# A change to a kernel

A Trainium2 kernel in Tile. Each change is traced through the code before it is run; then its result is given, and at the end why.

## The inputs

From the reference program:

~~~python
D_MODEL = 1024
BATCH = 1
SEQ = 256
DEPTH = 2
CTX_LEN = 256
GRID_W = 64
EPS = 1e-6
A_HEADS = 4
A_QK = 128
A_V = 256
A_WIDTH = A_HEADS * A_V
A_CHUNK = 64
F_BIAS_LO = 3.0
F_BIAS_HI = 6.0
B_HEADS = 8
B_QK = 64
B_V = 128
B_WIDTH = B_HEADS * B_V
B_QBLOCK = 128
ROPE_AXIS_DIM = B_QK // 2
ROPE_THETA = 10000.0
C_GROUPS = 4
C_GROUP_DIM = 256
C_WIDTH = C_GROUPS * C_GROUP_DIM
N_BRANCH = 3
COL_SIZES = (
    A_HEADS * A_QK, A_HEADS * A_QK, A_WIDTH, 4 * A_HEADS, A_WIDTH, A_WIDTH,
    B_HEADS * 2 * B_QK, B_HEADS * 2 * B_QK, B_WIDTH, B_WIDTH,
    C_WIDTH, C_WIDTH,
    N_BRANCH * D_MODEL,
)
D_IN = 2 * A_HEADS * A_QK + 3 * A_WIDTH + 4 * A_HEADS + 4 * B_HEADS * B_QK + 2 * B_WIDTH + 2 * C_WIDTH + N_BRANCH * D_MODEL
kernel_name = "hybrid_mlstm_diffattn_fourier_prefix_block"
_drawn_inputs = setup_inputs
def setup_inputs(seed: int = 0) -> dict:
    key = jax.random.key(seed)
    ks = jax.random.split(key, 24)
    f32 = jnp.float32
    nrm = lambda k, shape, s: jax.random.normal(k, shape, f32) * s
    f_base = jnp.linspace(F_BIAS_LO, F_BIAS_HI, A_HEADS, dtype=f32)
    zeros_h = jnp.zeros((A_HEADS,), f32)
    b_if = jnp.concatenate([zeros_h, f_base, zeros_h, f_base])[None, :] + nrm(ks[8], (DEPTH, 4 * A_HEADS), 0.1)
    return {
        "x": nrm(ks[0], (BATCH, SEQ, D_MODEL), 1.0),
        "c": nrm(ks[1], (BATCH, D_MODEL), 1.0),
        "ctx": nrm(ks[2], (BATCH, CTX_LEN, D_MODEL), 1.0),
        "c_ctx": nrm(ks[3], (D_MODEL,), 1.0),
        "norm_w": 1.0 + nrm(ks[4], (DEPTH, D_MODEL), 0.02),
        "w_ada": nrm(ks[5], (DEPTH, D_MODEL, 3 * D_MODEL), 0.5 * D_MODEL ** -0.5),
        "b_ada": nrm(ks[6], (DEPTH, 3 * D_MODEL), 0.02),
        "w_in": nrm(ks[7], (DEPTH, D_MODEL, D_IN), D_MODEL ** -0.5),
        "b_if": b_if,
        "a_norm_w": 1.0 + nrm(ks[9], (DEPTH, A_WIDTH), 0.02),
        "q_norm_w": 1.0 + nrm(ks[10], (DEPTH, B_QK), 0.02),
        "k_norm_w": 1.0 + nrm(ks[11], (DEPTH, B_QK), 0.02),
        "lambda_q1": nrm(ks[12], (DEPTH, B_QK), 0.1),
        "lambda_k1": nrm(ks[13], (DEPTH, B_QK), 0.1),
        "lambda_q2": nrm(ks[14], (DEPTH, B_QK), 0.1),
        "lambda_k2": nrm(ks[15], (DEPTH, B_QK), 0.1),
        "subln_w": 1.0 + nrm(ks[16], (DEPTH, B_V), 0.02),
        "w_a_out": nrm(ks[17], (DEPTH, A_WIDTH, D_MODEL), A_WIDTH ** -0.5),
        "w_b_out": nrm(ks[18], (DEPTH, B_WIDTH, D_MODEL), B_WIDTH ** -0.5),
        "w_c_out": nrm(ks[19], (DEPTH, C_WIDTH, D_MODEL), C_WIDTH ** -0.5),
        "w_out": nrm(ks[20], (DEPTH, D_MODEL, D_MODEL), D_MODEL ** -0.5),
    }
def setup_inputs(seed=0):
    import zlib
    import numpy as np
    out = dict(_drawn_inputs(seed))
    spreads = {}
    factors = {'norm_w': 8.0,
     'b_ada': 2.995,
     'a_norm_w': 8.0,
     'q_norm_w': 8.0,
     'k_norm_w': 8.0,
     'lambda_q1': 8.0,
     'lambda_k1': 6.671,
     'lambda_q2': 6.597,
     'lambda_k2': 8.0,
     'subln_w': 8.0}
    for name, (base, spread) in spreads.items():
        noise = np.random.default_rng([zlib.crc32(name.encode()), seed]).standard_normal(out[name].shape)
        drawn = base * np.exp(spread * noise) if base else spread * noise
        out[name] = jnp.asarray(drawn.astype(out[name].dtype))
    for name, factor in factors.items():
        out[name] = (out[name] * factor).astype(out[name].dtype)
    return out
~~~

## The kernel

This version passes the check below. Parts that the changes do not touch are left out, as marked.

~~~python
import math
from contextlib import ExitStack
import numpy as np
import concourse.bass as bass
import concourse.tile as tile
from concourse import mybir
from concourse._compat import with_exitstack
F32 = mybir.dt.float32
F32R = mybir.dt.float32r
ACTF = mybir.ActivationFunctionType
ALU = mybir.AluOpType
AX = mybir.AxisListType
# ... lines 13 to 15 left out
EPS = 1e-6
DEPTH = 2
KT = 8
O_AQ, O_AK, O_AV, O_AG, O_AO, O_AZ = 0, 512, 1024, 2048, 2064, 3088
# ... lines 20 to 26 stand in the diff
BACKLOG = 1500.0
SIDE_NS = 800.0
S_ORDER = ((0, 1, 2, 3), (1, 0, 3, 2))
def a_parts(d, stream):
# ... lines 31 to 34 left out
def shape_constants():
    n = np.arange(256)
    m = np.arange(129)
    ang = 2.0 * np.pi * ((n[:, None] * m[None, :]) % 256) / 256.0
    dft1 = np.concatenate([np.cos(ang), np.sin(ang)], axis=1).astype(np.float32)
    ang2 = 2.0 * np.pi * ((n[:, None] * n[None, :]) % 256) / 256.0
    dft2 = (np.concatenate([np.cos(ang2), np.sin(ang2)], axis=1) / 512.0).astype(np.float32)
    rows = 256 // 64
    row = np.repeat(np.arange(rows, dtype=np.float32), 64)
    col = np.tile(np.arange(64, dtype=np.float32), rows)
    inv = (np.float32(10000.0) ** (-np.arange(0, 32, 2, dtype=np.float32) / np.float32(32))).astype(np.float32)
    ar = (row[:, None] * inv).astype(np.float32)
    ac = (col[:, None] * inv).astype(np.float32)
    cr, sr, cc, sc = np.cos(ar), np.sin(ar), np.cos(ac), np.sin(ac)
    rope = np.concatenate([cr, cr, cc, cc, -sr, sr, -sc, sc], axis=1).astype(np.float32)
    s = np.arange(128)[:, None]
    t = np.arange(128)[None, :]
    misc = np.zeros((128, 512 + 2 + 256), np.float32)
# ... lines 53 to 61 left out
class Paced:
    def __init__(self, engine, clocks, key, fixed, per):
        self.engine, self.clocks, self.key, self.fixed, self.per = engine, clocks, key, fixed, per
    def __getattr__(self, name):
        f = getattr(self.engine, name)
        def call(*a, **k):
            n = 0
            for v in list(a) + list(k.values()):
                if hasattr(v, "shape"):
                    n = max(n, int(np.prod(v.shape[1:])))
            c = self.clocks
# ... lines 73 to 76 left out
def hybrid_kernel(ctx: ExitStack, tc: tile.TileContext, t):
    nc = tc.nc
    x_in, ctx_in, out = t["x"], t["ctx"], t["out"]
    clocks = {"pe": 0.0, "dve": 0.0, "act": 0.0}
    vector = Paced(nc.vector, clocks, "dve", 75, 1.04)
    scalar = Paced(nc.scalar, clocks, "act", 190, 0.83)
    const = ctx.enter_context(tc.tile_pool(name="const", bufs=1))
    wp = ctx.enter_context(tc.tile_pool(name="wp", bufs=1))
    gp = ctx.enter_context(tc.tile_pool(name="gp", bufs=1))
    sp = ctx.enter_context(tc.tile_pool(name="sp", bufs=1))
# ... lines 87 to 92 stand in the diff
        uid[0] += 1
        return f"{s}_{uid[0]}"
    def ctile(shape, dt, tag):
# ... lines 96 to 109 stand in the diff
        n = int(np.prod(b.shape[1:]))
        clocks["pe"] += max(n * 0.4167, 100) * (4 if b.dtype == F32 else 1)
        nc.tensor.matmul(out=o, lhsT=a, rhs=b, start=start, stop=stop)
    def transpose(o, a, idn):
        clocks["pe"] += 120
        nc.tensor.transpose(o, a, idn)
# ... lines 116 to 124 stand in the diff
    mask = misc[:, 0:256].rearrange("p (d b) -> p d b", d=2)
    ident = misc[:, 256:384]
    sel = misc[:, 512:514]
    selb = misc[:, 514:770].rearrange("p (j b) -> p j b", j=2)
# ... lines 129 to 135 left out
    def load_x(i):
        xt[i] = gen([128, 1024], F32, "xt")
        src = ctx_in if i < 2 else x_in
        r0 = 128 * (i % 2)
        nc.sync.dma_start(out=xt[i], in_=src[0, r0:r0 + 128, :])
# ... lines 141 to 166 left out
    p0 = ps_side()
# ... lines 168 to 170 left out
    scalar.activation(out=th, in_=pcol[:, 0:16], func=ACTF.Tanh, scale=0.5)
    th2 = ctile([128, 16], F32, "th2")
    vector.scalar_tensor_tensor(th2, th, 1.0, pcol[:, 0:16], op0=ALU.add, op1=ALU.mult)
    for j in range(2):
        vector.tensor_scalar(sct[:, :, j:j + 1], th2[:, 8 * j:8 * j + 8].unsqueeze(2), 0.5, None, op0=ALU.mult)
    nwcol = pcol[:, 16:32].rearrange("p (l k) -> p l k", l=2)
    awcol = ctile([128, 16], F32, "awcol")
    vector.tensor_scalar(awcol, pcol[:, 32:48], 0.25, None, op0=ALU.mult)
    slcol = ctile([128, 2], F32, "slcol")
    lam_init = [0.8 - 0.6 * math.exp(-0.3 * l) for l in range(DEPTH)]
    for l in range(DEPTH):
        vector.tensor_scalar(slcol[:, l:l + 1], pcol[:, 48 + l:49 + l], 0.5 * (1.0 - lam_init[l]), None, op0=ALU.mult)
# ... lines 183 to 193 stand in the diff
        vector.tensor_reduce(ls, pr, axis=AX.X, op=ALU.add)
        scalar.activation(out=ls, in_=ls, func=ACTF.Exp)
# ... lines 196 to 204 stand in the diff
            wv = wb.rearrange("p (a h f) -> p a h f", a=2, h=2)
            rv = ropet[:, :, 64:128].rearrange("p t (a h f) -> p t a h f", a=2, h=2)
            sv = sw.rearrange("p t (a h f) -> p t a h f", a=2, h=2)
            for tt in range(2):
# ... lines 209 to 221 stand in the diff
        nc.gpsimd.dma_start(out=brow[0:1, :], in_=t["b_ada"][l:l + 1, 512 * piece:512 * (piece + 1)])
        raws = []
        for q in range(4):
            r = gen([128, 2, 512], F32, "adaw")
# ... lines 226 to 229 left out
    def ada_mm(rows, dst):
        raws, brow = rows
        ps = ps_side()
        for k in range(KT):
            g = k % 4
            mm(ps[32 * g:32 * g + 32, :], sct[:, k, :], raws[k // 2][:, k % 2, :], k < 4, k >= 4 and g > 0)
        mm(ps[0:32, :], bsel, brow, False, True)
        scalar.copy(dst, ps)
    abt = {}
    def ada_cols(l, piece, rows, pc):
        for b in range(4):
            blk = 4 * piece + b
            mm(pc[:, 2 * blk:2 * blk + 2], rows[:, 128 * b:128 * (b + 1)], sel, True, True)
    def ada_finish(l, pc):
        ab = small([128, 2, 8, 2], "ab", 2)
        pv = pc[:, 0:32].rearrange("p (w k j) -> p w k j", w=2, j=2)
        vector.tensor_copy(ab[:, 1], pv[:, 0])
        vector.scalar_tensor_tensor(ab[:, 0], pv[:, 1], 1.0, nwcol[:, l, :].unsqueeze(2).to_broadcast([128, 8, 2]),
                                       op0=ALU.add, op1=ALU.mult)
        abt[l] = ab
    def ada_gen(l, pieces):
        acc = small([128, 32], "adac", 1)
        for p in pieces:
# ... lines 253 to 257 left out
            pc = ps_side()
# ... lines 259 to 270 left out
    def gate_bc(l, c0, stm):
        gb = small([128, 256], "gb", 2)
        ps = ps_side()
        mm(ps[:, 0:256], selb[:, stm, :], grow[l][:, c0:c0 + 256], True, True)
        scalar.copy(gb, ps[:, 0:256])
# ... lines 276 to 278 left out
    def norm_stats(xtile):
        junk = gen([128, 1024], F32, "junk")
        ss = small([128, 1], "nss", 4)
        scalar.activation(out=junk, in_=xtile, func=ACTF.Square, accum_out=ss)
        rstd_of(ss, D, [128, 1])
        vector.tensor_scalar(junk, xtile, ss, None, op0=ALU.mult)
        return junk
    def norm_apply(l, i, src, base):
        ab = abt[l]
        st = 0 if i < 2 else 1
        tmp = gen([128, 4, 128], F32, "ntmp")
        for k in range(4):
            kk = base + k
            if k == 0:
                scalar.activation(out=tmp[:, k, :], in_=src[:, k, :], func=ACTF.Identity,
                                     scale=ab[:, 0, kk, st:st + 1], bias=ab[:, 1, kk, st:st + 1])
            else:
                vector.tensor_scalar(tmp[:, k, :], src[:, k, :], ab[:, 0, kk, st:st + 1], ab[:, 1, kk, st:st + 1],
# ... lines 297 to 302 left out
        ps = ps_side()
# ... lines 304 to 311 left out
        r = wp.tile([128, 4, 256], F32, tag="raw", name=nm("raw"), bufs=RAWB)
# ... lines 313 to 324 left out
    def prefetch(i, held):
        while emitted["split"] < min(i + WB - held, len(plan)):
            while emitted["raw"] < min(emitted["split"] + RAWB, len(plan)):
                emit_raw(emitted["raw"])
                emitted["raw"] += 1
            emit_split(emitted["split"])
            emitted["split"] += 1
    cursor = [0]
    def next_piece(held=0):
# ... lines 334 to 374 left out
    def tm_chunk(lhs, tiles, evac, by_pair=False, between=None):
        pairs = [tiles[i:i + 2] for i in range(0, len(tiles), 2)]
        outs = [None] * len(pairs)
        w = {}
        if by_pair:
            w = {p: next_piece(p) for p in range(2)}
            todo = [(p, a) for a in range(len(pairs)) for p in range(2)]
        else:
            todo = [(p, a) for p in range(2) for a in range(len(pairs))]
        for q, (p, a) in enumerate(todo):
# ... lines 385 to 389 left out
            pr = pairs[a]
            if outs[a] is None:
                outs[a] = ps_main().rearrange("p (t f) -> p t f", t=2)
            for b, i in enumerate(pr):
# ... lines 394 to 400 left out
    def after(ns):
        return clocks["pe"] + ns
    def ready(ns=300):
        return max(clocks.values()) + ns
# ... lines 405 to 414 left out
    def tick():
        pe0 = clocks["pe"]
        for rec in list(side[:ACTIVE]):
            while not rec["done"] and rec["due"] <= clocks["pe"] < pe0 + SIDE_NS and \
                    max(clocks["dve"], clocks["act"]) < clocks["pe"] + BACKLOG:
                step(rec)
    def run(g):
        for _ in g:
# ... lines 423 to 431 left out
    def layer(l, P):
        last = l == DEPTH - 1
        T0 = 256 if last else 0
        NTOK = 512 - T0
        TILES = [2, 3] if last else [0, 1, 2, 3]
# ... lines 437 to 442 stand in the diff
            gh = gen([128, KT, 128], F32R, "gh")
            gl = gen([128, KT, 128], F32R, "gl")
            zb = zero128.unsqueeze(1).to_broadcast([128, KT, 128])
            scalar.copy(gh, zb)
            vector.tensor_copy(gl, zb)
            for src, dst in ((0, 0), (1, 64), (2, 32), (3, 96)):
                split(gw[:, :, 4 * src:4 * src + 4], gh[:, :, dst:dst + 4], gl[:, :, dst:dst + 4])
# ... lines 450 to 454 left out
            vector.tensor_scalar(pre, ps, P["bcol"], None, op0=ALU.add)
            ST["pre"] = pre
            yield
        def gates_side():
            pre = ST["pre"]
            e = gen([128, 512], F32, "lse")
            f = pre[64:128, :]
            scalar.activation(out=e[64:128, :], in_=f, func=ACTF.Abs)
            scalar.activation(out=e[64:128, :], in_=e[64:128, :], func=ACTF.Exp, scale=-1.0)
            scalar.activation(out=e[64:128, :], in_=e[64:128, :], func=ACTF.Ln, bias=1.0)
# ... lines 465 to 469 left out
            F, B = slice(0, 32), slice(32, 64)
# ... lines 471 to 473 left out
            scan(m[B, rev_c], lf[B, rev_c], ig[B, rev_c], 0.0, op0=ALU.add, op1=ALU.max)
            scan(m[B, rev_x], lf[B, rev_x], ig[B, rev_x], m[B, 0:1], op0=ALU.add, op1=ALU.max)
            Rc, Rx = gen([64, 384], F32, "Rc"), gen([64, 896], F32, "Rx")
            at = gen([64, 512], F32, "at")
            def cum(p, rev, o, src, init):
                n = src.shape[-1]
                if rev:
                    o, src = o[:, ::-1], src[:, ::-1]
                scan(o, cones[p, :].to_broadcast([32, n]), src, init, op0=ALU.mult, op1=ALU.add)
            for p, d in ((F, 0), (B, 1)):
                pc = {q[0]: q for q in a_parts(d, 0)}
                for st, t0, n, o in a_parts(d, 1):
                    init = 0.0
                    if st in pc:
                        _, c0, cn, co = pc[st]
                        cum(p, d, Rc[p, co:co + cn], lf[p, c0:c0 + cn], 0.0)
                        e = co if d else co + cn - 1
                        init = Rc[p, e:e + 1]
                        own = Rc[p, co + 128 * st - c0:co + 128 * st - c0 + 128]
                    else:
                        own = Rx[p, o + 128 * st - t0:o + 128 * st - t0 + 128]
                    cum(p, d, Rx[p, o:o + n], lf[p, t0:t0 + n], init)
                    yield 0
                    vector.tensor_tensor(at[p, 128 * st:128 * st + 128], ig[p, 128 * st:128 * st + 128], own,
                                            op=ALU.subtract)
                for z, Rz in ((0, Rc), (1, Rx)):
                    for st, t0, n, o in a_parts(d, z):
                        vector.tensor_tensor(Rz[p, o:o + n], Rz[p, o:o + n], m[p, t0:t0 + n], op=ALU.subtract)
            dR = dp.tile([8, 1280], F32, tag="dR", name=nm("dR"), bufs=2)
            for z in range(2):
                if not last:
                    nc.gpsimd.dma_start(out=dR[4 * z:4 * z + 4, 0:384], in_=Rc[32 * z:32 * z + 4, :])
# ... lines 506 to 518 stand in the diff
                    vector.tensor_copy(dst, v)
            ST["acol"], ST["ecol"] = acol, ecol
        def a_proj(h):
            s = {}
# ... lines 523 to 525 left out
            scalar.copy(vh[:, :, 256:258], ones_pair.unsqueeze(1).to_broadcast([128, 4, 2]))
            scalar.copy(vl[:, :, 256:258], zero128[:, 0:2].unsqueeze(1).to_broadcast([128, 4, 2]))
# ... lines 528 to 538 left out
            s["qk"] = (qkh, qkl)
            def ev(u, ps):
                if u == 0:
                    split(ps, qkh[:, 0, 0:NTOK], qkl[:, 0, 0:NTOK])
                else:
                    split(ps, qkh[:, 1, :], qkl[:, 1, :], scale=128.0 ** -0.5)
            def rhs(u, kt):
                return hslice(kt, T0, NTOK) if u == 0 else hslice(kt, 0, 512)
# ... lines 547 to 553 stand in the diff
            yield from fm_chunk(hrhs(T0, NTOK), evo, NTOK)
            def evz(u, ps):
                scalar.activation(out=G[:, u, :], in_=ps, func=ACTF.Tanh, scale=0.5)
                vector.scalar_tensor_tensor(G[:, u, :], G[:, u, :], 1.0, ps, op0=ALU.add, op1=ALU.mult)
                vector.scalar_tensor_tensor(G[:, u, :], to[:, u, :], 1.0, G[:, u, :], op0=ALU.add, op1=ALU.mult)
            yield from fm_chunk(hrhs(T0, NTOK), evz, NTOK)
            s["G"] = G
        ones_pair = misc[:, 384:386]
        def a_side(h):
            s = ST[h]
            (qkh, qkl), (vh, vl) = s["qk"], s["v"]
            while "acol" not in ST:
                yield after(1000)
            acol, ecol, dR = ST["acol"], ST["ecol"], ST["dR"]
            def load_R(z, d):
                Rt = gen([128, 896], F32, "Rb")
                o, n = (0, 384) if z == 0 else (384, 896)
                nc.gpsimd.dma_start(out=Rt[:, 0:n], in_=dR[4 * d + h:4 * d + h + 1, o:o + n].to_broadcast([128, n]))
# ... lines 572 to 584 stand in the diff
                                            op=ALU.mult)
                yield ready(0)
            H = gen([128, 4, 256], F32, "H")
            rr = small([128, 2, 4, 1], "rr", 2)
            def weigh(ui):
# ... lines 590 to 620 stand in the diff
                    o = where[st, i]
# ... lines 622 to 636 stand in the diff
                if ui + 1 < len(units):
                    nxt = yield from weigh(ui + 1)
                yield now[3]
                for i in (2 * units[ui][0], 2 * units[ui][0] + 1):
                    weighted_sum(ui, *now[:3], i)
                    yield after(800)
            hs = small([128, 4], "hs", 2)
            junk = small([128, 256], "junk", 1)
            for i in TILES:
                scalar.activation(out=junk, in_=H[:, i, :], func=ACTF.Square, accum_out=hs[:, i:i + 1])
            i0 = TILES[0]
            rstd_of(hs[:, i0:4], 256, [128, NTL])
            for i in TILES:
                vector.tensor_scalar(H[:, i, :], H[:, i, :], hs[:, i:i + 1], None, op0=ALU.mult)
            while "G" not in s:
                yield after(1000)
            yield ready(2500)
            for dh in range(2):
                ps = ps_side()
                for q, i in enumerate(TILES):
                    transpose(ps[:, 128 * q:128 * q + 128], H[:, i, 128 * dh:128 * dh + 128], ident)
                g = s["G"][:, dh, :]
                b = 8 * l + 2 * h + dh
                vector.scalar_tensor_tensor(g, ps[:, 0:NTOK], awcol[:, b:b + 1], g, op0=ALU.mult, op1=ALU.mult)
                yield after(800)
            ST["ya"][h] = s["G"]
        def b_proj(g):
            s = {}
            Q = gen([128, NTL, 256], F32, "Q")
            K = gen([128, 4, 256], F32, "K")
            def evq(a, pr, ps):
                scalar.copy(Q[:, 2 * a:2 * a + 2, :], ps)
            def evk(a, pr, ps):
                scalar.copy(K[:, 2 * a:2 * a + 2, :], ps)
            yield from tm_chunk(hlhs, TILES, evq)
            yield from tm_chunk(hlhs, [0, 1, 2, 3], evk)
            vt = [gen([128, 4, 256], F32R, "vt") for _ in range(2)]
            def evv(a, pr, ps):
                for hd in range(2):
                    split(ps[:, :, 128 * hd:128 * hd + 128], vt[hd][:, 2 * a:2 * a + 2, 0:128],
                          vt[hd][:, 2 * a:2 * a + 2, 128:256])
            yield from tm_chunk(hlhs, [0, 1, 2, 3], evv)
# ... lines 679 to 685 stand in the diff
            yield from fm_chunk(hrhs(T0, NTOK), evz, NTOK)
            s["G"] = G
        def rope(X, nt, wts, has_ctx):
            wb, cw, sw = wts
            if has_ctx:
                v = X[:, 0:2, :].rearrange("p t (s f) -> p (t s) f", f=64)
                vector.tensor_tensor(v, v, wb.unsqueeze(1).to_broadcast([128, 8, 64]), op=ALU.mult)
# ... lines 693 to 695 left out
            for tt in range(2):
                xv = X[:, x0 + tt, :].rearrange("p (s a h f) -> p s a h f", s=4, a=2, h=2)
                tv = tmp[:, tt, :].rearrange("p (s a h f) -> p s a h f", s=4, a=2, h=2)
                sv = sw[:, tt, :].rearrange("p (a h f) -> p a h f", a=2, h=2)
                for hh in range(2):
                    vector.tensor_tensor(tv[:, :, :, hh, :], xv[:, :, :, 1 - hh, :],
                                            sv[:, :, hh, :].unsqueeze(1).to_broadcast([128, 4, 2, 16]), op=ALU.mult)
                yield 0
                c = X[:, x0 + tt, :].rearrange("p (s f) -> p s f", f=64)
                vector.tensor_tensor(c, c, cw[:, tt, :].unsqueeze(1).to_broadcast([128, 4, 64]), op=ALU.mult)
                yield 0
# ... lines 707 to 712 stand in the diff
            qs = st[:, 0:nq]
            ks = st[:, 16:32]
            for X, n, ss in ((K, 4, ks), (Q, NTL, qs)):
                sq = gen([128, n, 256], F32, "sq")
                vector.tensor_tensor(sq, X, X, op=ALU.mult)
                yield 0
                vector.tensor_reduce(ss, sq.rearrange("p t (s f) -> p (t s) f", f=64), axis=AX.X, op=ALU.add)
                yield 0
            if NTL == 2:
                vector.tensor_copy(st[:, 8:16], st[:, 0:8])
            rstd_of(st, 64, [128, 32])
            yield ready(3500)
            kv = K.rearrange("p t (s f) -> p (t s) f", f=64)
            vector.tensor_tensor(kv, kv, ks.unsqueeze(2).to_broadcast([128, 16, 64]), op=ALU.mult)
            qsc = small([128, 2, 16], "qsc", 2)
            vector.tensor_scalar(qsc[:, 0, 0:nq], qs, 0.125, None, op0=ALU.mult)
            vector.tensor_scalar(qsc[:, 1, 0:nq], qs, -0.125, None, op0=ALU.mult)
            yield 0
            yield from rope(K, 4, P["k"], True)
            yield from rope(Q, NTL, P["q"], not last)
            yield ready()
            def qk_transpose(X, nt, n, name):
                ps = ps_side()
                for i in range(nt):
                    transpose(ps[:, 128 * i:128 * i + 128], X[:, i, 128 * hd:128 * hd + 128], ident)
                T = gen([128, 2, n], F32R, name)
                split(ps[:, 0:n], T[:, 0, :], T[:, 1, :])
                return T
            O = gen([128, NTL, 2, 128], F32, "O")
            os_ = small([128, NTL * 2], "os", 2)
            junk = small([128, 256], "junk", 1)[:, 0:128]
# ... lines 744 to 758 stand in the diff
                vector.tensor_scalar(Pt[:, 1, 0:n], Pt[:, 1, 0:n], ll[:, 1:2], None, op0=ALU.mult)
                vector.scalar_tensor_tensor(Pt[:, 0, 0:n], Pt[:, 0, 0:n], ll[:, 0:1], Pt[:, 1, 0:n],
                                               op0=ALU.mult, op1=ALU.add)
                return Pt, ready()
            def w_transpose(Pt, n):
                ps = ps_side()
                for k in range(n // 128):
                    transpose(ps[:, 128 * k:128 * k + 128], Pt[:, 0, 128 * k:128 * k + 128], ident)
                W = gen([128, 2, 512], F32R, "W")
                split(ps[:, 0:n], W[:, 0, 0:n], W[:, 1, 0:n])
                return W
            def pv(hd, i, W, n):
                ps = ps_side()
                nk = n // 128
                for k in range(nk):
                    for z in range(2):
                        mm(ps[:, 0:256], W[:, z, 128 * k:128 * k + 128], vt[hd][:, k, :], k == 0 and z == 0,
# ... lines 776 to 781 stand in the diff
            pend = []
            for it in items + [None] * LAG:
                cur = None
                if it is not None and it[1] == 0:
                    hd = it[0]
                    kT = qk_transpose(K, 4, 512, "kT")
                    yield 0
                    qT = qk_transpose(Q, NTL, NTOK, "qT")
                    at_qk = ready()
                if len(pend) == LAG or it is None and pend:
                    cur = pend.pop(0)
                    yield cur[3]
                    W = w_transpose(cur[2], cur[4])
                    at_w = ready()
                if it is not None:
# ... lines 797 to 807 stand in the diff
                if cur is not None:
                    yield at_w
                    pv(cur[0], cur[1], W, cur[4])
                    yield 0
            rstd_of(os_, 128, [128, NTL * 2])
            yield ready(3000)
            ov = O.rearrange("p t h f -> p (t h) f")
            vector.tensor_tensor(ov, ov, os_.unsqueeze(2).to_broadcast([128, NTL * 2, 128]), op=ALU.mult)
            while "G" not in s:
                yield after(1000)
            yield ready()
            for hd in range(2):
                ps = ps_side()
                for i in range(NTL):
                    transpose(ps[:, 128 * i:128 * i + 128], O[:, i, hd, :], ident)
                gg = s["G"][:, hd, :]
                vector.scalar_tensor_tensor(gg, ps[:, 0:NTOK], slcol[:, l:l + 1], gg, op0=ALU.mult, op1=ALU.mult)
                yield after(500)
# ... lines 826 to 840 stand in the diff
            yield from fm_chunk(hrhs(T0, NTOK), evz, NTOK)
            s["G"] = G
        def c_side(g):
            s = ST["c", g]
            Uh, Ul = s["U"]
            if "dft" not in ST:
                ST["dft"] = load_dft()
                yield after(6000)
# ... lines 849 to 856 stand in the diff
            for dh in range(2):
                for q in range(ns):
                    ps = ps_side()
                    for k in range(2):
                        c = slice(128 * dh, 128 * dh + 128)
                        three(ps[:, 0:258], (Uh[:, 2 * q + k, c], Ul[:, 2 * q + k, c]), (dft1h[:, k, :], dft1l[:, k, :]),
                              k == 0, k == 1)
                    v = ps[:, 0:258].rearrange("p (c m) -> p c m", c=2)
                    split(v, Th[:, dh, :, q, 0:129], Tl[:, dh, :, q, 0:129])
                    yield 0
            while "G" not in s:
                yield after(1000)
            yield ready()
            for eh in range(2):
                pq = []
                for cs in range(2):
                    ps = ps_side()
                    for dh in range(2):
                        c = slice(256 * cs + 128 * eh, 256 * cs + 128 * eh + 128)
                        three(ps[:, 0:mw * ns], (dft2h[:, dh, c], dft2l[:, dh, c]),
                              (Th[:, dh, cs].rearrange("p s m -> p (s m)"), Tl[:, dh, cs].rearrange("p s m -> p (s m)")),
                              dh == 0, dh == 1)
                    pq.append(ps[:, 0:mw * ns].rearrange("p (s m) -> p s m", s=ns)[:, :, 0:129])
                YQ = gen([128, ns, 386], F32, "YQ")
                Y, Qs = YQ[:, :, 0:256], YQ[:, :, 256:385]
                scalar.copy(Qs, pq[1])
                vector.tensor_tensor(Y[:, :, 0:129], pq[0], Qs, op=ALU.subtract)
                vector.tensor_tensor(Y[:, :, 255:128:-1], pq[0][:, :, 1:128], Qs[:, :, 1:128], op=ALU.add)
                gg = s["G"][:, eh, :].rearrange("p (s m) -> p s m", s=ns)
                vector.tensor_tensor(gg, Y, gg, op=ALU.mult)
                yield ready(0)
            ST["yc"][g] = s["G"]
        yacc = {}
# ... lines 890 to 896 stand in the diff
                def evm(u, ps, tt=tt):
                    scalar.activation(out=tt[:, u, :], in_=ps, func=ACTF.Tanh, scale=0.5)
                for q, ns in enumerate(fm_chunk(hrhs(T0, NTOK), evm, NTOK)):
                    if dd == 0 and q % 3 == 0 and q < 12:
                        split_y(q // 3)
                    yield
# ... lines 903 to 909 stand in the diff
                        return
                    vector.scalar_tensor_tensor(tt[:, u, :], tt[:, u, :], 1.0, ps, op0=ALU.add, op1=ALU.mult)
                    vector.tensor_tensor(yacc[dd][:, u, :], yacc[dd][:, u, :], tt[:, u, :], op=ALU.add)
                    if final:
                        split(yacc[dd][:, u, :], yfin[dd][0][:, u, :], yfin[dd][1][:, u, :])
                def rhs(u, kt):
                    yh, yl = ys[kt // 2]
                    return yh[:, kt % 2, :], yl[:, kt % 2, :]
                yield from fm_chunk(rhs, evz, NTOK)
        yfin = {}
        ST["ya"], ST["yb"], ST["yc"] = {}, {}, {}
        xn = {}
        def w_out_main(after):
            def lhs(kt, i):
                yh, yl = yfin[kt // 2]
                c = 128 * i - T0
                return yh[:, kt % 2, c:c + 128], yl[:, kt % 2, c:c + 128]
            if not last:
                for i in TILES:
                    xn[i] = gen([128, 1024], F32, "xn")
            for stm, cc in [(a, b) for a in ((1,) if last else (0, 1)) for b in range(4)]:
                c0 = 256 * cc
                gb = gate_bc(l, c0, stm)
                tl = (2 * stm, 2 * stm + 1)
                if not last:
                    xr = gen([128, 2, 256], F32, "xr")
                    nc.scalar.dma_start(out=xr, in_=(ctx_in, x_in)[stm][0, :, c0:c0 + 256]
                                        .rearrange("(b p) f -> p b f", p=128))
                def ev(a, pr, ps):
                    tmp = gen([128, 2, 256], F32, "wtmp")
                    vector.tensor_tensor(tmp, ps, gb.unsqueeze(1).to_broadcast([128, 2, 256]), op=ALU.mult)
                    for b, i in enumerate(pr):
                        res = xt[i][:, c0:c0 + 256] if last else xr[:, b, :]
                        dst = tmp[:, b, :] if last else xn[i][:, c0:c0 + 256]
                        vector.tensor_tensor(dst, tmp[:, b, :], res, op=ALU.add)
                    if last:
                        for b, i in enumerate(pr):
                            nc.sync.dma_start(out=out[0, 128 * (i - 2):128 * (i - 1), c0:c0 + 256], in_=tmp[:, b, :])
# ... lines 948 to 950 left out
        return dict(a_proj=a_proj, b_proj=b_proj, c_proj=c_proj, merge=merge, w_out=w_out_main, ST=ST, xn=xn)
    def plan_layer(l):
        w = t["w_in"][l]
        for kind, i in order[l]:
            if kind == "A":
# ... lines 956 to 959 left out
            elif kind == "B":
                for o in (O_BQ, O_BK, O_BV, O_BZ):
                    wcols(w, (o + 256 * i, 256))
            elif kind == "C":
                for o in (O_CU, O_CZ):
                    wcols(w, (o + 256 * i, 256))
            elif kind == "M":
                wx = t[("w_a_out", "w_b_out", "w_c_out")[i]][l]
                for dd in range(4):
                    wcols(w, (O_MG + 1024 * i + 256 * dd, 256))
                    wcols(wx, (256 * dd, 256))
# ... lines 971 to 980 stand in the diff
    xT = {}
    for i in range(4):
        xs = norm_stats(xt[i])
        xt[i] = None
        xT[i] = gen([128, 8, 128], F32, "xT")
# ... lines 986 to 992 stand in the diff
        ada_mm(raws.pop(p), rows)
        pc = ps_side()
        ada_cols(0, p, rows, pc)
# ... lines 996 to 998 left out
    for i in range(4):
        for b in range(2):
            f = norm_apply(0, i, xT[i][:, 4 * b:4 * b + 4, :], 4 * b)
            if prev:
# ... lines 1003 to 1009 stand in the diff
            run(L["a_proj"](i))
        elif kind == "B":
            run(L["b_proj"](i))
        elif kind == "C":
            run(L["c_proj"](i))
        elif kind == "M":
            if i == 0:
                drain([ST[h]["rec"] for h in range(4)])
            else:
                drain([ST["bc"[i - 1], g]["rec"] for g in range(4)])
            mo = L["morder"]
            run(L["merge"](i, ("ya", "yb", "yc")[i], mo.index(i) == 0, mo.index(i) == 2))
        else:
            run(L["w_out"](L.get("after")))
    def next_norm(stm):
        xn = L["xn"]
# ... lines 1026 to 1041 left out
    L["after"] = next_norm
    L["morder"] = [0, 1, 2]
    recs = []
    P1 = None
    for kind, i in order[0]:
        if (kind, i) == ("M", 2):
            recs.append(launch(ada_gate_gen(0)))
# ... lines 1049 to 1055 stand in the diff
        xt[i] = L["xn"][i]
    L = layer(1, P1)
    L["morder"] = [0, 1, 2]
    recs = []
    for kind, i in order[1]:
        if (kind, i) == ("M", 2):
            recs.append(launch(ada_gate_gen(1)))
        if kind == "W":
            drain(recs)
        do(L, kind, i)
_INS = ["x", "c", "ctx", "c_ctx", "norm_w", "w_ada", "b_ada", "w_in", "b_if", "a_norm_w", "q_norm_w", "k_norm_w",
        "lambda_q1", "lambda_k1", "lambda_q2", "lambda_k2", "subln_w", "w_a_out", "w_b_out", "w_c_out", "w_out"]
def kernel(**inputs):
# ... lines 1069 to 1072 left out
    given = {n: np.ascontiguousarray(inputs[n]) for n in _INS}
    given.update(shape_constants())
    for n, a in given.items():
        arrays[f"in_{n}_dram"] = a
        aps[n] = nc.dram_tensor(f"in_{n}_dram", a.shape, mybir.dt.from_np(a.dtype), kind="ExternalInput").ap()
# ... lines 1078 to 1082 left out
~~~

## The check

Each version is built for the chip and then run in the instruction-level simulator with its race detector on. The run must end, and the outputs must be finite and agree with the reference within bounds. A version can fail by a data race, a semaphore race, a deadlock, NaN or inf, wrong values, a read of memory that it has not written, or a refusal by the build. The simulator fills memory that was never written with NaN and refuses most reads of bytes that still belong to an earlier tile. Tile gives a tile its slot at its first write; tiles of one tag take their slots in the order in which the code first writes them, while other ready work may be reordered; a deadlock over slots is found when the kernel is built.

## Change 1, to the kernel above

~~~diff
--- before.py
+++ after.py
@@ -20,7 +20,7 @@
 O_BQ, O_BK, O_BV, O_BZ = 4112, 5136, 6160, 7184
 O_CU, O_CZ, O_MG = 8208, 9232, 10256
 NGEN = 28
-MAINB, TWOB, SIDEB = 2, 2, 2
+MAINB, SIDEB = 2, 6
 RAWB, WB = 4, 3
 ACTIVE = 2
 LAG = 2
@@ -87,6 +87,8 @@
     pp = ctx.enter_context(tc.tile_pool(name="pp", bufs=1, space=PSUM))
     dp = ctx.enter_context(tc.tile_pool(name="dp", bufs=1, space=DRAM))
     ctx.enter_context(tc.manual_schedule())
+    def follow(a, b):
+        clocks[a] = max(clocks[a], clocks[b] + 100)
     uid = [0]
     normers = []
     def nm(s):
@@ -96,14 +98,17 @@
         return const.tile(shape, dt, tag=tag, name=nm(tag))
     def gen(shape, dt, name):
         return gp.tile(shape, dt, tag="g", name=nm(name), bufs=NGEN)
+    def gen_pair(shape, name):
+        if 8 * int(np.prod(shape[1:])) <= 4128:
+            p = gen([shape[0], 2] + shape[1:], F32R, name)
+            return p[:, 0], p[:, 1]
+        return gen(shape, F32R, name), gen(shape, F32R, name)
     def small(shape, tag, bufs=2, dt=F32):
         return sp.tile(shape, dt, tag=tag, name=nm(tag), bufs=bufs)
     def ps_main():
         return pp.tile([128, 512], F32, tag="pm", name=nm("pm"), bufs=MAINB)
     def ps_side():
         return pp.tile([128, 512], F32, tag="ps", name=nm("ps"), bufs=SIDEB)
-    def ps_two():
-        return pp.tile([128, 2, 512], F32, tag="p2", name=nm("p2"), bufs=TWOB)
     def f32(ap):
         return ap.bitcast(F32)
     def mm(o, a, b, start, stop):
@@ -116,9 +121,11 @@
     def split(src, hi, lo, scale=None):
         if scale is None:
             scalar.copy(hi, src)
+            follow("dve", "act")
             vector.tensor_tensor(lo, src, f32(hi), op=ALU.subtract)
         else:
             scalar.activation(out=hi, in_=src, func=ACTF.Copy, scale=scale)
+            follow("dve", "act")
             vector.scalar_tensor_tensor(lo, src, scale, f32(hi), op0=ALU.mult, op1=ALU.subtract)
     misc = ctile([128, 770], F32, "misc")
     nc.sync.dma_start(out=misc, in_=t["k_misc"])
@@ -183,11 +190,21 @@
     def rstd_of(ss, n, shape):
         nc.gpsimd.tensor_scalar(ss, ss, 1.0 / n, EPS, op0=ALU.mult, op1=ALU.add)
         nc.gpsimd.tensor_tensor(ss, ss, chalf.to_broadcast(shape), op=ALU.pow)
-    def layer_params(l):
-        p = {}
-        lamt = gen([128, 4, 64], F32, "lamt")
+    def load_params(l):
+        p = {"lamt": gen([128, 4, 64], F32, "lamt"), "bcol": small([128, 1], "bcol", 2)}
+        nc.gpsimd.memset(p["bcol"], 0.0)
+        for src, dst in ((0, 0), (1, 64), (2, 32), (3, 96)):
+            nc.gpsimd.dma_start(out=p["bcol"][dst:dst + 4, :],
+                                in_=t["b_if"][l, 4 * src:4 * src + 4].rearrange("(a o) -> a o", o=1))
+        for i, n in enumerate(("q_norm_w", "k_norm_w")):
+            wb = small([128, 64], f"wb{i}", 2)
+            nc.gpsimd.dma_start(out=wb, in_=t[n][l:l + 1, :].to_broadcast([128, 64]))
+            p["qk"[i]] = wb
         for i, n in enumerate(("lambda_q1", "lambda_k1", "lambda_q2", "lambda_k2")):
-            nc.gpsimd.dma_start(out=lamt[:, i, :], in_=t[n][l:l + 1, :].to_broadcast([128, 64]))
+            nc.gpsimd.dma_start(out=p["lamt"][:, i, :], in_=t[n][l:l + 1, :].to_broadcast([128, 64]))
+        return p
+    def layer_params(l, p):
+        lamt = p.pop("lamt")
         pr = gen([128, 2, 64], F32, "lampr")
         vector.tensor_tensor(pr, lamt[:, 0:4:2, :], lamt[:, 1:4:2, :], op=ALU.mult)
         ls = small([128, 2], "lams", 1)
@@ -196,9 +213,8 @@
         nlam = small([128, 1], "nlam", 2)
         vector.scalar_tensor_tensor(nlam, ls[:, 1:2], lam_init[l], ls[:, 0:1], op0=ALU.subtract, op1=ALU.subtract)
         p["nlam"] = nlam
-        for i, n in enumerate(("q_norm_w", "k_norm_w")):
-            wb = small([128, 64], f"wb{i}", 1)
-            nc.gpsimd.dma_start(out=wb, in_=t[n][l:l + 1, :].to_broadcast([128, 64]))
+        for i in range(2):
+            wb = p["qk"[i]]
             cw = small([128, 2, 64], f"cw{i}", 1)
             vector.tensor_tensor(cw, ropet[:, :, 0:64], wb.unsqueeze(1).to_broadcast([128, 2, 64]), op=ALU.mult)
             sw = small([128, 2, 64], f"sw{i}", 1)
@@ -209,13 +225,6 @@
                 for hh in range(2):
                     vector.tensor_tensor(sv[:, tt, :, hh, :], rv[:, tt, :, hh, :], wv[:, :, 1 - hh, :], op=ALU.mult)
             p["qk"[i]] = (wb, cw, sw)
-        bcol = small([128, 1], "bcol", 2)
-        vector.memset(bcol, 0.0)
-        for src, dst in ((0, 0), (1, 64), (2, 32), (3, 96)):
-            nc.gpsimd.dma_start(out=bcol[dst:dst + 4, :],
-                                in_=t["b_if"][l, 4 * src:4 * src + 4].rearrange("(a o) -> a o", o=1))
-        p["bcol"] = bcol
-        return p
     def ada_rows(l, piece, dma):
         brow = gen([32, 512], F32, "brow")
         vector.memset(brow, 0.0)
@@ -437,6 +446,12 @@
         NTL = len(TILES)
         w_in = t["w_in"][l]
         ST = {}
+        def gate_tile(br, i):
+            if NTOK == 512:
+                return gen([128, 2, NTOK], F32, "G")
+            if i % 2 == 0:
+                ST["gt", br] = gen([128, 4, NTOK], F32, "G")
+            return ST["gt", br][:, 2 * (i % 2):2 * (i % 2) + 2, :]
         def gates_main():
             gw = gen([128, KT, 16], F32, "gw")
             nc.sync.dma_start(out=gw, in_=w_in[:, O_AG:O_AG + 16].rearrange("(k p) f -> p k f", p=128))
@@ -506,13 +521,14 @@
                 nc.gpsimd.dma_start(out=dR[4 * z:4 * z + 4, 384:1280], in_=Rx[32 * z:32 * z + 4, :])
             ST["dR"] = dR
             yield ready()
-            acol = small([128, 4, 64], "acol", 1)
-            ecol = small([128, 4, 64], "ecol", 1)
+            acol = small([128, 4, 2, 4], "acol", 1)
+            ecol = small([128, 4, 2, 4], "ecol", 1)
             for src, dst, ex in ((at, acol, False), (m, ecol, True)):
                 ps = ps_side()
                 v = ps[:, 0:256].rearrange("p (i c) -> p i c", c=64)
                 for i in range(4):
                     transpose(v[:, i, :], src[:, 128 * i:128 * i + 128], ident[0:64, 0:64])
+                v = v.rearrange("p i (d c) -> p i d c", d=2)[:, :, :, 0:4]
                 if ex:
                     scalar.activation(out=dst, in_=v, func=ACTF.Exp, scale=-1.0)
                 else:
@@ -547,7 +563,7 @@
             yield from fm_chunk(rhs, ev, (NTOK, 512))
             ST[h] = s
             s["rec"] = launch(a_side(h))
-            G = gen([128, 2, NTOK], F32, "Ga")
+            G = gate_tile("a", h)
             to = gen([128, 2, NTOK], F32, "to")
             def evo(u, ps):
                 scalar.activation(out=to[:, u, :], in_=ps, func=ACTF.Tanh, scale=0.5)
@@ -572,13 +588,18 @@
                 return Rt
             units = [(z, d) for z in ((1,) if last else (0, 1)) for d in range(2)]
             Rn = {0: load_R(*units[0])}
-            S = [gen([128, 2, 512], F32, "S") for _ in range(2)]
+            if last:
+                St = gen([128, 4, NTOK], F32, "S")
+                S = [St[:, j, :] for j in range(4)]
+            else:
+                St = [gen([128, 2, NTOK], F32, "S") for _ in range(2)]
+                S = [St[j // 2][:, j % 2, :] for j in range(4)]
             Sd = gen([128, 4, 2, 128], F32, "Sd")
             for j in range(4):
                 ps = ps_side()
                 three(ps[:, 0:NTOK], (qkh[:, 1, 128 * j:128 * j + 128], qkl[:, 1, 128 * j:128 * j + 128]),
                       (qkh[:, 0, 0:NTOK], qkl[:, 0, 0:NTOK]), True, True)
-                scalar.copy(S[j // 2][:, j % 2, T0:512], ps[:, 0:NTOK])
+                scalar.copy(S[j], ps[:, 0:NTOK])
                 if j in TILES:
                     c = 128 * j - T0
                     vector.tensor_tensor(Sd[:, j], ps[:, c:c + 128].unsqueeze(1).to_broadcast([128, 2, 128]), mask,
@@ -590,31 +611,32 @@
                 z, d = units[ui]
                 parts = a_parts(d, z)
                 n = (384, 896)[z]
-                col = 32 * d + h
                 R = Rn.pop(ui)
                 if ui + 1 < len(units):
                     Rn[ui + 1] = load_R(*units[ui + 1])
                 for st, t0, w, o in parts:
-                    vector.tensor_scalar(R[:, o:o + w], R[:, o:o + w], acol[:, st, col:col + 1], 0.0,
+                    vector.tensor_scalar(R[:, o:o + w], R[:, o:o + w], acol[:, st, d, h:h + 1], 0.0,
                                             op0=ALU.add, op1=ALU.min)
                 yield 0
+                follow("act", "dve")
                 scalar.activation(out=R[:, 0:n], in_=R[:, 0:n], func=ACTF.Exp)
+                follow("dve", "act")
                 where = {}
                 for st, t0, w, o in parts:
                     for b in range(t0 // 128, (t0 + w) // 128):
                         where[st, b] = o + 128 * b - t0
                     cuts = sorted({t0, t0 + w} | {c for c in (128 * st, 128 * st + 128) if t0 <= c <= t0 + w})
                     for c0, c1 in zip(cuts, cuts[1:]):
-                        src = Sd[:, st, d, :] if c0 == 128 * st else S[st // 2][:, st % 2, c0:c1]
+                        src = Sd[:, st, d, :] if c0 == 128 * st else S[st][:, c0 - T0:c1 - T0]
                         r = R[:, o + c0 - t0:o + c1 - t0]
                         vector.tensor_tensor(r, r, src, op=ALU.mult)
                         yield 0
                 Ah, Al = gen([128, 896], F32R, "Ah"), gen([128, 896], F32R, "Al")
+                follow("act", "dve")
                 split(R[:, 0:n], Ah[:, 0:n], Al[:, 0:n])
                 return Ah, Al, where, ready()
             def weighted_sum(ui, Ah, Al, where, i):
                 z, d = units[ui]
-                col = 32 * d + h
                 ps = ps_side()
                 ss = [q[0] for q in a_parts(d, z) if (q[0], i) in where]
                 for q, st in enumerate(ss):
@@ -622,15 +644,12 @@
                     three(ps[:, 0:258], (Ah[:, o:o + 128], Al[:, o:o + 128]), (vh[:, st, :], vl[:, st, :]),
                           q == 0, q == len(ss) - 1)
                 r = rr[:, d, i, :]
-                vector.tensor_copy(den[:, i, :], ps[:, 256:257])
-                vector.scalar_tensor_tensor(r, den[:, i, :], -1.0, den[:, i, :], op0=ALU.mult, op1=ALU.max)
-                vector.tensor_tensor(r, r, ecol[:, i, col:col + 1], op=ALU.max)
+                vector.tensor_scalar(r, ps[:, 256:257], 0.0, ecol[:, i, d, h:h + 1], op0=ALU.abs_max, op1=ALU.max)
                 vector.reciprocal(r, r)
                 if d == 0:
                     scalar.activation(out=H[:, i, :], in_=ps[:, 0:256], func=ACTF.Copy, scale=r)
                 else:
                     vector.scalar_tensor_tensor(H[:, i, :], ps[:, 0:256], r, H[:, i, :], op0=ALU.mult, op1=ALU.add)
-            den = small([128, 4, 1], "den", 2)
             nxt = yield from weigh(0)
             for ui in range(len(units)):
                 now = nxt
@@ -679,7 +698,7 @@
             s["Q"], s["K"], s["v"] = Q, K, vt
             ST["b", g] = s
             s["rec"] = launch(b_side(g))
-            G = gen([128, 2, NTOK], F32, "Gb")
+            G = gate_tile("b", g)
             def evz(u, ps):
                 scalar.activation(out=G[:, u, :], in_=ps, func=ACTF.Tanh, scale=0.5)
                 vector.scalar_tensor_tensor(G[:, u, :], G[:, u, :], 1.0, ps, op0=ALU.add, op1=ALU.mult)
@@ -707,6 +726,8 @@
             vector.tensor_tensor(X[:, x0:nt, :], X[:, x0:nt, :], tmp, op=ALU.add)
         def b_side(g):
             s = ST["b", g]
+            if "nlam" not in P:
+                layer_params(l, P)
             Q, K, vt = s["Q"], s["K"], s["v"]
             nq = 4 * NTL
             st = small([128, 32], "bst", 2)
@@ -744,15 +765,18 @@
             def softmax(hd, i, p2, n):
                 c0 = 4 * i + 2 * hd
                 mx = small([128, 2], "mx", 2)
-                vector.tensor_reduce(mx, p2[:, :, 0:n], axis=AX.X, op=ALU.max)
+                for m_ in range(2):
+                    vector.tensor_reduce(mx[:, m_:m_ + 1], p2[m_][:, 0:n], axis=AX.X, op=ALU.max)
                 vector.tensor_tensor(mx, mx, qsc[:, 1, c0:c0 + 2], op=ALU.mult)
+                follow("act", "dve")
                 yield 0
                 Pt = gen([128, 2, 512], F32, "Pt")
                 ll = small([128, 2], "ll", 2)
                 for m_ in range(2):
-                    scalar.activation(out=Pt[:, m_, 0:n], in_=p2[:, m_, 0:n], func=ACTF.Exp,
+                    scalar.activation(out=Pt[:, m_, 0:n], in_=p2[m_][:, 0:n], func=ACTF.Exp,
                                          scale=qsc[:, 0, c0 + m_:c0 + m_ + 1], bias=mx[:, m_:m_ + 1],
                                          accum_out=ll[:, m_:m_ + 1])
+                follow("dve", "act")
                 yield 0
                 vector.reciprocal(ll, ll)
                 vector.tensor_tensor(ll[:, 1:2], ll[:, 1:2], P["nlam"], op=ALU.mult)
@@ -776,6 +800,7 @@
                            k == nk - 1 and z == 1)
                 o = O[:, i, hd, :]
                 scalar.copy(o, ps[:, 0:128])
+                follow("dve", "act")
                 vector.tensor_tensor(o, o, ps[:, 128:256], op=ALU.add)
                 scalar.activation(out=junk, in_=o, func=ACTF.Square, accum_out=os_[:, 2 * i + hd:2 * i + hd + 1])
             items = [(hd, i) for hd in range(2) for i in range(NTL)]
@@ -797,11 +822,11 @@
                     hd, i = it
                     n = 256 if TILES[i] < 2 else 512
                     yield at_qk
-                    p2 = ps_two()
+                    p2 = [ps_side(), ps_side()]
                     for z, (a, b) in enumerate(((0, 0), (0, 1), (1, 0))):
                         for m_ in range(2):
                             r = slice(64 * m_, 64 * m_ + 64)
-                            mm(p2[:, m_, 0:n], qT[r, a, 128 * i:128 * i + 128], kT[r, b, 0:n], z == 0, z == 2)
+                            mm(p2[m_][:, 0:n], qT[r, a, 128 * i:128 * i + 128], kT[r, b, 0:n], z == 0, z == 2)
                     yield after(400)
                     Pt, at = yield from softmax(hd, i, p2, n)
                     pend.append((hd, i, Pt, at, n))
@@ -826,15 +851,14 @@
             ST["yb"][g] = s["G"]
         def c_proj(g):
             s = {}
-            Uh = gen([128, NTL, 256], F32R, "Uh")
-            Ul = gen([128, NTL, 256], F32R, "Ul")
+            Uh, Ul = gen_pair([128, NTL, 256], "U")
             def evu(a, pr, ps):
                 split(ps, Uh[:, 2 * a:2 * a + 2, :], Ul[:, 2 * a:2 * a + 2, :])
             yield from tm_chunk(hlhs, TILES, evu)
             s["U"] = (Uh, Ul)
             ST["c", g] = s
             s["rec"] = launch(c_side(g))
-            G = gen([128, 2, NTOK], F32, "Gc")
+            G = gate_tile("c", g)
             def evz(u, ps):
                 scalar.activation(out=G[:, u, :], in_=ps, func=ACTF.Tanh, scale=0.5)
                 vector.scalar_tensor_tensor(G[:, u, :], G[:, u, :], 1.0, ps, op0=ALU.add, op1=ALU.mult)
@@ -849,8 +873,7 @@
             dft1h, dft1l, dft2h, dft2l = ST["dft"]
             ns = NTL // 2
             mw = 129 if ns == 2 else 130
-            Th = gen([128, 2, 2, ns, mw], F32R, "Th")
-            Tl = gen([128, 2, 2, ns, mw], F32R, "Tl")
+            Th, Tl = gen_pair([128, 2, 2, ns, mw], "T")
             if mw > 129:
                 for T in (Th, Tl):
                     scalar.copy(T[:, :, :, 0, 129], zero128[:, 0:4].rearrange("p (a b) -> p a b", a=2))
@@ -890,7 +913,7 @@
         def merge(br, key, first, final):
             ys = {}
             def split_y(q):
-                ys[q] = (gen([128, 2, NTOK], F32R, "yh"), gen([128, 2, NTOK], F32R, "yl"))
+                ys[q] = gen_pair([128, 2, NTOK], "y")
                 split(ST[key].pop(q), ys[q][0], ys[q][1])
             for dd in range(4):
                 tt = gen([128, 2, NTOK], F32, "mt")
@@ -903,7 +926,7 @@
                 if first:
                     yacc[dd] = gen([128, 2, NTOK], F32, "yacc")
                 if final:
-                    yfin[dd] = (gen([128, 2, NTOK], F32R, "yfh"), gen([128, 2, NTOK], F32R, "yfl"))
+                    yfin[dd] = gen_pair([128, 2, NTOK], "yf")
                 def evz(u, ps, tt=tt, dd=dd):
                     if first:
                         vector.scalar_tensor_tensor(yacc[dd][:, u, :], tt[:, u, :], 1.0, ps, op0=ALU.add, op1=ALU.mult)
@@ -971,10 +994,8 @@
             elif kind == "W":
                 for cc in range(4 if l == DEPTH - 1 else 8):
                     wcols(t["w_out"][l], (256 * (cc % 4), 256))
-    base = [("A", 0), ("A", 1), ("A", 2), ("A", 3), ("B", 0), ("M", 0), ("B", 1), ("B", 2), ("B", 3),
-            ("C", 0), ("C", 1), ("C", 2), ("C", 3), ("M", 1), ("M", 2), ("W", 0)]
-    pairs = [(b, i) for i in range(4) for b in "AB"]
-    order = [base, pairs + [("M", 0), ("C", 0), ("C", 1), ("C", 2), ("C", 3), ("M", 1), ("M", 2), ("W", 0)]]
+    C, M = [("C", i) for i in range(4)], [("M", i) for i in range(3)] + [("W", 0)]
+    order = [[(b, i) for b in "AB" for i in range(4)] + M[:1] + C + M[1:], [(b, i) for i in range(4) for b in "AB"] + C + M]
     for l in range(DEPTH):
         plan_layer(l)
     raws = {p: ada_rows(0, p, nc.sync.dma_start) for p in (2, 3, 0)}
@@ -986,7 +1007,8 @@
         for b in range(2):
             scalar.copy(xT[i][:, 4 * b:4 * b + 4, :], transpose_half(xs, b))
     raws[1] = ada_rows(0, 1, nc.sync.dma_start)
-    P = layer_params(0)
+    P0 = load_params(0)
+    prefetch(0, 0)
     acc0 = small([128, 32], "adac", 1)
     for p in (2, 3, 0, 1):
         rows = gen([128, 512], F32, "adar")
@@ -1003,7 +1025,7 @@
                 prev()
             prev = f
     prev()
-    L = layer(0, P)
+    L = layer(0, P0)
     def do(L, kind, i):
         ST = L["ST"]
         if kind == "A":
@@ -1049,7 +1071,7 @@
             recs.append(launch(ada_gen(1, (2, 3, 0, 1))))
         if kind == "W":
             drain(recs)
-            P1 = layer_params(1)
+            P1 = load_params(1)
         do(L, kind, i)
     drain(normers[:1])
     for i in (2, 3):
~~~

### Trace

1. The diff, in order.
- `SIDEB` 2 to 6; `TWOB`, `ps_two` and tag `p2` go.
- `follow` raises a build-time clock; it is called in `split`, `weigh`, `softmax` and `pv`.
- `gen_pair` puts hi and lo into one `g` slot if they fit in 4128 bytes.
- `load_params` takes over the parameter DMAs; `layer_params` moves into `b_side`. `wb` gets 2 buffers; the `bcol` memset moves to GpSimd.
- `gate_tile` shares one G between two heads when NTOK is 256.
- `acol`/`ecol` become [128,4,2,4]; `S` becomes a list of four slices.
- The denominator becomes one `tensor_scalar`; `den` goes.
- Scores use two `ps` tiles; U, T, y and yf use `gen_pair`.
- The layer orders change; `prefetch(0, 0)` comes early.

2. PSUM space. Before: 2 `pm`, 2 `p2` of two banks, 2 `ps`: 8 banks. Now 2 + 6 = 8, each [128,512] fp32 = 2 KiB, one bank.

3. The score matmuls. Do row halves 0:64 and 64:128 share a bank? For z=0, m_=0 writes `p2[0]` and m_=1 writes `p2[1]`; the two tiles are live together, so they have two banks. The Trainium skill (PSUM) warns about different row tiles in one bank; here each half keeps its own. Start at z=0 and stop at z=2 are per bank, so no group clears another's bits. `softmax` reads `p2[m_][:, 0:n]` with n = 256 or 512, exactly what was written, and `mx[:, m_:m_+1]` fills both columns before the multiply.

4. Can the `ps` tag lock up? A `b_side` holds two banks from its matmuls to the second Exp and calls no `ps_side` in between. With `ACTIVE = 2`, two such generators hold 4, and 2 remain for transient users, as many as the old `ps` had. `c_side` holds at most `pq[0]` plus the one being made, but there is no yield within that pair. `a_side` uses one per step. If slots rotate, a reuse of a `p2` bank needs four allocations by others between two nearby yields; `SIDE_NS` of 800 ns of PE work per tick restrains that. The middle of `step` and `launch` is left out, so this closes only as far as those bounds go.

5. `g` slot size. Largest tile: Th at ns=2, 2·2·2·129·4 = 4128 bytes. `gate_tile` and the last-layer `St`: 4·256·4 = 4096. `gen_pair` at NTL=2: U 8·512 = 4096, joined; y and yf 8·512 = 4096, joined; T 8·(2·2·1·130) = 4160, kept separate. At NTL=4, U is 8192 and separate. No slot grows. In `sp`, `acol` and `ecol` shrink from 1024 to 128 bytes each, while `wb` adds 512 in all: a net fall.

6. `gen_pair` views. `p[:, 0]` of [128,2,2,256] is [128,2,256]; `f32(hi)` bitcasts 4-byte to 4-byte. Hi is written by ScalarE, then read by VectorE writing lo in another byte range. Tile orders that by access history. Operands start at partition 0, so no quadrant mismatch arises.

7. `acol`. The transposes put 64 columns per i; old column 32·d + h. The view `(d c)` with d=2 has c=32, and `0:4` keeps h. `acol[:, st, d, h:h + 1]` is the same value. The copy reads [128,4,2,4] from PSUM into the same shape, all written by the transposes.

8. `S`. Layer 0: T0=0, S[j] is [128,512] and `c0 - T0` is c0. Layer 1: T0=256, S[j] is [128,256], written from `ps[:, 0:256]`; targets 256..511 map to 0..255. Is any t0 below 256 there? Only z=1 runs, and the old code filled only columns `T0:512` of each S, with a passing result under NaN fill, so no smaller t0 is read. `Sd` is unchanged.

9. Denominator. Old: max(-den, den), then max with ecol. New: `abs_max` with 0.0 gives |den|, then max with the pointer scalar `ecol[:, i, d, h:h + 1]`. One PSUM tensor input, one SBUF scalar, an fp32 SBUF output: legal by the PSUM access rules. The shapes are [128,1] throughout.

10. Parameters. Who writes `nlam`, `cw`, `sw` before use? `b_side` runs `layer_params(l, P)` before anything else when `"nlam" not in P`, and the call contains no yield, so a second `b_side` finds them. P is the very dict handed to `layer`. `p["qk"[i]]` is first wb, then the triple that `rope` takes. `bcol` is zeroed on all 128 partitions and then filled at 0, 64, 32, 96; `gates_main` reads it later. Layer 1's `cw` (one buffer) is written after layer 0's B work has been drained at its `("M", 1)`.

11. `gate_tile`. Layer 1, h=0 makes a [128,4,256] tile and uses 0:2; h=1 uses 2:4; h=2 makes a new one under the same key. h=0's slice is held in `s["G"]`, so the overwritten key loses nothing. The merge pops both halves, and the slot is freed after both.

12. Orders. `plan_layer` and the main loops read the same `order`, so pieces stay matched. Layer 0 is A0–3, B0–3, M0, C0–3, M1, M2, W; each merge drains its producers. Layer 1 puts C before M0, all producers still ahead. `prefetch(0, 0)` stands after `plan_layer`, and splits three pieces with `WB = 3`.

13. `g` slots, 28. Before, at B3 of layer 0, four yacc stood; now four ya gates stand instead: equal. Added: `lamt` until the first `b_side`. Lost: the drain of A after B0, so A3's side may linger into B1 with Q, K, two vt and G per pending B. In layer 1 pairing halves the gates, U and y. The total cannot be formed, since pacing lines are left out; this is the one remaining deadlock risk.

14. Weighing. Indices, shapes, operands and PSUM banks all close. The riskiest new access is the pair of `ps` tiles held over yields in `b_side`; `b_side` itself makes no `ps_side` call before the Exp reads, and for the other generators this rests on the bounds of step 4. A slot deadlock from the new layer 0 order stays possible but is not shown by any printed line. The forecast is a pass.

Verdict before the run: it passes the check (chance of passing: 70 in 100).

### Result

The version deadlocked.

~~~text
DeadlockException: Deadlock detected!
Tile raw_2018_13903 (needed by I-13904, InstDMACopy from kernel.py::325) is waiting for a slot of tag 'raw' of pool 'wp' (bufs=4); all of that tag's slots are held by raw_1982_13635, raw_1991_13699, raw_1995_13733, raw_2012_13864.
Tile Al_1999_13771 (needed by I-13773, InstTensorTensor from kernel.py::74) is waiting for a slot of tag 'g' of pool 'gp' (bufs=28); all of that tag's slots are held by Ah_1998_13770, G_1446_9589, G_1510_10147, G_1685_11457, G_1767_12056, G_1918_13202, G_1969_13533, K_1837_12565, O_1893_13050, Pt_1967_13524, Q_1836_12564, Rb_1885_13009, Rb_1955_13440, S_1886_13011, Sd_1887_13012, U_1910_13134, U_1932_13290, U_1956_13453, U_1977_13603, W_1987_13676, vh_1779_12139, vl_1780_12140, vt_1751_11909, vt_1752_11910, vt_1870_12867, vt_1871_12868, xn_1302_8651, xn_1303_8652.
If the tiles on a line above must be live at the same time, raise bufs= for their tag or give some of them another tag.
  line 1101, in kernel: with tile.TileContext(nc) as tc:
~~~

## Trying a fix

The second line is the root: `Al_1999`, the low half in `weigh`'s `split`, finds all 28 `g` slots held. `xn_1302` and `xn_1303` place this in layer 1. Every C projection is already out: four `U` and two C gates stand beside four A and B gates. By the numbering, A3's side holds eight slots (`vh`, `vl`, `S`, `Sd`, two `Rb`, `Ah`), seven without `Al`; B2's side likely holds `vt_1751`, `vt_1752`, `O`, `Pt`, `W`; B3 waits with `Q`, `K`, two `vt`. That is 2 + 6 + 4 + 7 + 5 + 4 = 28. The stuck `raw` load is likely a consequence. The new `order` set it off by moving C before M0, so six C slots outlive A3's drain. This repair puts M0's drain before C; only layer 1's entry needs it, and no slot is added.

~~~diff
--- before.py
+++ after.py
@@ -996,5 +996,5 @@
                     wcols(t["w_out"][l], (256 * (cc % 4), 256))
     C, M = [("C", i) for i in range(4)], [("M", i) for i in range(3)] + [("W", 0)]
-    order = [[(b, i) for b in "AB" for i in range(4)] + M[:1] + C + M[1:], [(b, i) for i in range(4) for b in "AB"] + C + M]
+    order = [[(b, i) for b in "AB" for i in range(4)] + M[:1] + C + M[1:], [(b, i) for i in range(4) for b in "AB"] + M[:1] + C + M[1:]]
     for l in range(DEPTH):
         plan_layer(l)
~~~

At A3's drain the four `U` and two C gates do not exist yet, so the printed set of 28 falls to 22 and `Al` fits, as does the next `Ah` and `Al` pair. Layer 1 regains the passing version's order, now with paired gates, U, y and yf and one `S`, so later phases need fewer slots. The plan follows the same list. The risk is B sides lagging because of `follow`, or a value fault that the deadlock hid. Chance of passing: 80 in 100.

The patched version was refused by the build.

~~~text
DOES NOT COMPILE: (TensorScalarPtr: I-886)Source Kernel "kernel:"File "kernel.py",line 74 [INTERNAL_ERROR] [NCC_IXCG864] ISA check failed
 6# 0x000055ACFD72759B in bin/walrus_driver
[cut]
~~~

### A second try, on top of the first

The deadlock is gone, so the order was that fault; the build now gets as far as code generation and shows a second fault. It refuses `TensorScalarPtr` I-886, issued through `Paced`, with "ISA check failed"; the trace is cut and names no operand. The change altered two vector pointer-scalar calls. The one on `acol` keeps its old ops and still passes a [128,1] slice. The denominator call in `weighted_sum` is new: `abs_max` with immediate 0.0, then `max` with pointer `ecol[:, i, d, h:h + 1]`. No other printed call uses `abs_max` or puts an immediate before a pointer, so it is likely the refused one. Step 9 checked only memory access. The repair needs max(|den|, ecol) from forms already accepted, without `den` and without two PSUM inputs.

~~~diff
--- before.py
+++ after.py
@@ -645,5 +645,6 @@
                           q == 0, q == len(ss) - 1)
                 r = rr[:, d, i, :]
-                vector.tensor_scalar(r, ps[:, 256:257], 0.0, ecol[:, i, d, h:h + 1], op0=ALU.abs_max, op1=ALU.max)
+                vector.scalar_tensor_tensor(r, ps[:, 256:257], -1.0, ecol[:, i, d, h:h + 1], op0=ALU.mult, op1=ALU.max)
+                vector.tensor_tensor(r, ps[:, 256:257], r, op=ALU.max)
                 vector.reciprocal(r, r)
                 if d == 0:
~~~

First r = max(-den, ecol), then r = max(den, r), which equals max(|den|, ecol). Each instruction takes one PSUM tensor and one SBUF tensor, all [128,1] fp32; immediate `mult` with a PSUM source stands in `split`, and `max` was used on r before. No tile is added. One more vector call moves the build-time clock, a slight risk for slots. A refusal from `acol`, or a value fault never yet simulated, is the rest. Chance of passing: 82 in 100.

The patched version passed the check.

The runs confirm both hunks: with the first the deadlock gave way to the ISA refusal, and with the second the check passes, though the patched version was not run on a chip. Both cure their faults. Given up are C before M0 in layer 1 and the one-instruction denominator. The first cause's "holds eight slots" should be seven, since `Al` is awaited. The six C slots matter because they are taken before A3's drain, not because they outlive it. "Step 9 checked only memory access" is false: it also traced value and shapes. The runs do not show whether `abs_max` or the operand order was refused.

## Why change 1 failed

The rule is in the message: tiles of a tag that are live together must fit its `bufs`. Before the change, the old list's `pairs + [("M", 0), ("C", 0), ...` protected layer 1, because in `do` an `M` with `i == 0` drains the four `a_side` generators before any C slot is taken.

The second fault is independent: an instruction must pass the ISA check at code generation, whatever its memory access and arithmetic. The old denominator used three instructions that the passing version already built with.

On a chip. The build stops while the instructions are being ordered, so no program exists and nothing reaches a chip.

The trace in hindsight. Step 12 stopped short at "Layer 1 puts C before M0, all producers still ahead." That is true, but it only matched data dependencies and weight pieces, and did not ask which tiles the moved `("M", 0)` used to free. `do` prints the drain, `c_proj` the `U` allocation, and `a_side` its own tiles.

Step 13 did reach slot deadlock, but looked for it in layer 0, whose order still has `M[:1]` before `C`. For layer 1 it credited the halved gates and `U` without listing the live set. Step 14 then tied the risk to "the new layer 0 order", "not shown by any printed line"; a printed line shows layer 1's new order. Step 14's "all close" does not show that the build accepts every instruction, since the build refused one. Step 5 measured slot bytes, not the number of slots. The exact overlap depends on pacing, so the printed code supports a strong suspicion, not a computed total.

Step 9 took "legal by the PSUM access rules" for legal altogether. Its value and its operand placement hold, but the call brought in `abs_max` and an immediate before a pointer, neither used by any other printed `tensor_scalar`. That made it an unproven form, to be weighed as a risk of refusal. The patched version builds the same value from forms that the kernel already used.

To carry over. When a change reorders phases in a kernel with one shared tile tag, list for each moved phase the drain and the frees it carried, and count the tiles live across the new gap against `bufs`, in every layer's order. Matching producers and consumers does not show that the slots suffice. Treat an op or operand form that the kernel has not used before as a separate risk: legal memory access and right arithmetic do not show that the build accepts it.
